# A change to a kernel

A Trainium2 kernel in Tile. Each change is traced through the code before it is run; then its result is given, and at the end why.

## The inputs

From the reference program:

~~~python
D_MODEL = 1024
BATCH = 1
SEQ = 512
DEPTH = 2
GRID_W = 64
CTX_LEN = 256
MIX_W = D_MODEL
DA_HEAD_DIM = 64
DA_W = MIX_W // 2
DA_HEADS = DA_W // (2 * DA_HEAD_DIM)
FN_W = MIX_W - DA_W
FN_GROUPS = 4
FN_GW = FN_W // FN_GROUPS
Q_BLOCK = 128
ROPE_THETA = 10000.0
ROPE_AXIS_DIM = DA_HEAD_DIM // 2
HY_FILTER_EMB = 33
HY_FILTER_HIDDEN = 64
HY_DECAY_TARGET = 1e-2
HY_FAST_DECAY = 0.3
HY_SLOW_DECAY = 1.5
FFN_HIDDEN = ((8 * D_MODEL // 3 + 127) // 128) * 128
N_MOD = 6
LN_EPS = 1e-5
F32 = jnp.float32
kernel_name = 'hybrid_diffattn_fnet_hyena_convffn_dit'
~~~

The reference program's inputs, by name, type and shape:

~~~text
x: float32 [1, 512, 1024]
c: float32 [1, 1024]
ctx: float32 [1, 256, 1024]
c_ctx: float32 [1024]
mod_w: float32 [2, 1024, 6144]
mod_b: float32 [2, 6144]
ln1_g: float32 [2, 1024]
ln1_b: float32 [2, 1024]
ln2_g: float32 [2, 1024]
ln2_b: float32 [2, 1024]
ffn_w_in: float32 [2, 1024, 5632]
ffn_conv_w: float32 [2, 3, 5632]
ffn_conv_b: float32 [2, 5632]
ffn_w_out: float32 [2, 2816, 1024]
da_w_in: float32 [1, 1024, 2048]
da_w_out: float32 [1, 1024, 1024]
da_lam_q1: float32 [1, 64]
da_lam_k1: float32 [1, 64]
da_lam_q2: float32 [1, 64]
da_lam_k2: float32 [1, 64]
da_subln_g: float32 [1, 128]
hy_w_in: float32 [1, 1024, 3072]
hy_conv_w: float32 [1, 3, 3072]
hy_conv_b: float32 [1, 3072]
hy_f_w1: float32 [1, 33, 64]
hy_f_b1: float32 [1, 64]
hy_f_w2: float32 [1, 64, 64]
hy_f_b2: float32 [1, 64]
hy_f_w3: float32 [1, 64, 64]
hy_f_b3: float32 [1, 64]
hy_f_freq: float32 [1, 64]
hy_f_w4: float32 [1, 64, 2048]
hy_d: float32 [1, 1024]
hy_w_out: float32 [1, 1024, 1024]
~~~

## The kernel

This version passes the check below. Parts that the changes do not touch are left out, as marked.

~~~python
import math
from contextlib import ExitStack
import numpy as np
import concourse.bass as bass
import concourse.tile as tile
from concourse import mybir
from concourse.masks import make_identity
F32 = mybir.dt.float32
F32R = mybir.dt.float32r
AF = mybir.ActivationFunctionType
ALU = mybir.AluOpType
AX = mybir.AxisListType
PSUM = bass.MemoryType.PSUM
DRAM = bass.MemoryType.DRAM
D = 1024
L = 512
LC = 256
KD = D // 128
FH = 2816
NF = FH // 128
NH = 4
EPS = 1e-5
ALPHA = 4.0**0.25
LAM0 = 0.2
POST = 0.8
TWO_PI = 2.0 * math.pi
MAGIC = 12582912.0
# ... lines 28 to 30 left out
def r12(a):
    u = np.ascontiguousarray(a, np.float32).view(np.uint32)
    u = (u + np.uint32(0x7FF) + ((u >> np.uint32(12)) & np.uint32(1))) & np.uint32(0xFFFFF000)
    return u.view(np.float32)
def parts(a):
    a = np.asarray(a, np.float64)
    hi = r12(a.astype(np.float32))
    lo = r12((a - hi.astype(np.float64)).astype(np.float32))
    return np.stack([hi, lo])
# ... lines 40 to 93 left out
def layouts(I):
    A = {}
# ... lines 96 to 140 left out
class Trunk:
    WB = 4
    EARLY = 2
    PROG = "fAhAAfAxAAxAAhmxfMfnnfffnffftctctctc"
    SPOTS = "s1rrrrrr"
    def __init__(self, tc, I, out, dbg=None):
        self.tc, self.nc, self.I, self.out, self.dbg = tc, tc.nc, I, out, dbg or {}
    def dump(self, name, ap):
        if name in self.dbg:
            self.nc.sync.dma_start(self.dbg[name], ap)
    def pool(self, name, bufs=1, **kw):
        return self.tc.tile_pool(name=name, bufs=bufs, reuse_waits="tile", **kw)
    def bank(self, tag, bufs, name, n=1):
        shape = [128, 512] if n == 1 else [128, n, 512]
        return self.ps.tile(shape, F32, tag=tag, bufs=bufs, name=name)
    def h_tiles(self, name):
        return tuple(
            Halves([self.H.tile([128, 4, L], F32R, tag=f"h{x}{i}", name=f"{name}{x}{i}") for i in range(2)])
            for x in "hl"
        )
    def raw(self, src, name):
        t = self.W.tile([128, 2048], F32, tag="raw", bufs=3, name=name)
        self.nc.sync.dma_start(t if len(src.shape) == 2 else t.rearrange("p (k d) -> p k d", k=2), src)
        return t
    def constant(self, pool, src, shape, name, **kw):
        ts = []
        for i in range(2):
            t = pool.tile(shape, F32R, name=f"{name}{i}", **kw)
            self.nc.gpsimd.dma_start(t, src[i])
            ts.append(t)
        return ts
    def sub(self, lo, src, hi, eng="dve"):
        e = self.nc.vector if eng == "dve" else self.nc.gpsimd
        e.tensor_tensor(lo, src, hi.bitcast(F32), op=ALU.subtract)
    def split(self, hi, lo, src, eng="dve"):
        self.nc.scalar.copy(hi, src)
        self.sub(lo, src, hi, eng)
    def wtile(self, tag, shape, name):
        n = self.turn.get(tag, 0)
        self.turn[tag] = n + 1
        n %= sum(b for _, b in self.rings)
        for pool, bufs in self.rings:
            if n < bufs:
                return pool.tile(shape, F32R, tag=tag, bufs=bufs, name=name)
            n -= bufs
    def wsplit(self, raw, name, take=(None, None)):
        hs, ls = [], []
        for i in range(2):
            h, l = ((take[i] or self.wtile)(f"w{x}", [128, 1024], f"{name}{x}{i}") for x in "hl")
            self.split(h, l, raw[:, i * 1024 : (i + 1) * 1024])
            hs.append(h)
            ls.append(l)
        return hs, ls
    def mm3(self, ps, lh, ll, rh, rl, first=True, last=True):
        mm = self.nc.tensor.matmul
        mm(ps, ll, rh, start=first, stop=False, skip_group_check=True)
        mm(ps, lh, rl, start=False, stop=False, skip_group_check=True)
        mm(ps, lh, rh, start=False, stop=last, skip_group_check=True)
    def proj(self, outs, w):
        hs, ls = w
        for k in range(KD):
            for ps, col, th, tl, cols in outs:
                o = (k % 4) * 256 + col * 128
                self.mm3(
                    ps, hs[k // 4][:, o : o + 128], ls[k // 4][:, o : o + 128], th[:, k, cols], tl[:, k, cols],
                    k == 0, k == KD - 1,
                )
    def tiny(self, tag, n):
        t = self.sm.tile([128, n], F32, tag=tag, bufs=2, name=tag)
        return [t[:, i : i + 1] for i in range(n)]
    def rstd(self, r, var, eps, scale=1.0):
        nc = self.nc
        nc.scalar.activation(r, var, AF.Sqrt, bias=eps, scale=scale)
        nc.vector.reciprocal(r, r)
    def mod_jobs(self, l, piece):
        nc = self.nc
        acc = self.cst.tile([128, D], F32, tag="acc", name=f"acc{l}{piece}")
        nc.gpsimd.memset(acc, 0.0)
        nc.sync.dma_start(acc[0:1], self.I["modb"][l : l + 1, piece * D : (piece + 1) * D])
        for k in range(0, KD, 2):
            w = self.raw(self.I["modw"][l, piece, k : k + 2].rearrange("k p d -> p k d"), f"mw{l}{piece}{k}")
            for i in range(2):
                c = self.cT[:, k + i, 0:1]
                nc.vector.scalar_tensor_tensor(acc, w[:, i * D : (i + 1) * D], c, acc, op0=ALU.mult, op1=ALU.add)
            yield
        for _ in range(2):
            yield
        if piece in (2, 5):
            g = self.cst.tile([128, D], F32, tag="gate", name=f"g{l}{piece}")
            for h in range(2):
                ps = self.spare(f"pmr{h}")
                hs = slice(h * 512, (h + 1) * 512)
                nc.tensor.matmul(ps, self.ones, acc[:, hs], start=True, stop=True)
                nc.scalar.copy(g[:, hs], ps)
            self.mods[l, piece, 0] = g
        else:
            ps = self.spare("pmf")
            for m in range(KD):
                nc.tensor.matmul(
                    ps[:, 2 * m : 2 * m + 2], acc[:, m * 128 : (m + 1) * 128], self.ones[:, 0:2], start=True,
                    stop=True, skip_group_check=True,
                )
            m = self.mod_tile(l, piece, 0)
            nc.vector.tensor_scalar(m, ps[:, 0:16:2], 1.0 if piece in (1, 4) else 0.0, None, op0=ALU.add)
            self.mods[l, piece, 0] = m
        yield
    def mod_queue(self, pieces):
        for l, piece in pieces:
            yield from self.mod_jobs(l, piece)
    def mod_step(self, n=1):
        for _ in range(n):
            next(self.modq, None)
    def mod(self, l, piece):
        while (l, piece, 0) not in self.mods:
            next(self.modq)
        return self.mods[l, piece, 0]
    def mod_tile(self, l, piece, s):
        return self.cst.tile([128, KD], F32, tag=f"mod{piece}{s}", name=f"mod{l}{piece}{s}")
    def ln_rows(self, l, which, scale):
        rows = []
        for i in range(2):
            t = self.rows.tile([128, D], F32, tag=f"row{i}", name=f"ln{l}{which}{i}")
            self.nc.sync.dma_start(t, self.I["ln"][l, 2 * which + i : 2 * which + i + 1].broadcast_to((128, D)))
            if scale != 1.0:
                self.nc.gpsimd.tensor_scalar(t, t, scale, 0.0, op0=ALU.mult, op1=ALU.add)
            rows.append(t)
        return rows
    def run(self):
        nc, tc, I = self.nc, self.tc, self.I
        with ExitStack() as es:
            enter = es.enter_context
            self.cst = enter(tc.tile_pool(name="cst", bufs=1))
            self.sm = enter(tc.tile_pool(name="sm", bufs=1))
            self.W = enter(tc.tile_pool(name="W", bufs=1))
            self.rings, self.turn = [(self.W, self.WB)], {}
            self.H = enter(tc.tile_pool(name="H", bufs=1))
            self.dr = enter(tc.tile_pool(name="dr", bufs=1, space=DRAM))
            self.mods = {}
            self.modq = self.mod_queue([(0, 2), (0, 4), (0, 3)])
            hp = enter_pool(self.pool("hc", side="right"))
            ch = hp.pool.tile([128, KD, LC], F32R, name="ch")
            cl = hp.pool.tile([128, KD, LC], F32R, name="cl")
            with tc.tile_pool(name="ps0", bufs=1, space=PSUM) as self.ps:
                fp = enter_pool(self.pool("filt", side="right"))
                self.setup()
                with self.pool("start") as sp:
                    th, tl = self.start(sp, fp.pool, ch, cl)
                fp.close()
            mp = enter_pool(self.pool("mT"))
            mT = mp.pool.tile([128, 8, L], F32, name="mT")
            with self.pool("ps1", space=PSUM) as self.ps:
                self.spare = lambda name: self.bank("pj", 2, name)
                with self.pool("att") as self.p:
                    fp = self.attention(th, tl, ch, cl, mT, hp)
                fp.close()
            wp = enter_pool(self.pool("W2", side="right"))
            self.rings.append((wp.pool, 1))
            xp = enter_pool(self.pool("X0", side="right"))
            xs = self.x_tiles(xp.pool, [I["x"][t * 128 : (t + 1) * 128] for t in range(4)], ALPHA)
            pp = enter_pool(self.pool("ps2", space=PSUM))
            self.ps = pp.pool
            self.spare = lambda name: self.bank("big", 4, name, 2)[:, 0]
            with self.pool("tmp1", 4) as self.tmp, self.pool("rows1") as self.rows:
                th, tl = self.h_tiles("f0")
                self.mixed(0, mT, I["dao"], xs, th, tl)
            mp.close()
            self.modq = self.mod_queue([(0, 5), (1, 1), (1, 0)])
            th, tl = self.ffn(0, xs, th, tl, "m1")
            xd = self.dr.tile([4, 128, D], F32, name="xd")
            for t in range(4):
                nc.sync.dma_start(xd[t], xs[t])
            xp.close()
            self.modq = self.mod_queue([(1, 2), (1, 4), (1, 3)])
            vp = enter_pool(self.pool("yx"))
            y = vp.pool.tile([128, KD, L], F32, name="yx")
            with self.pool("hy") as p:
                pp = self.hyena(p, th, tl, y, pp)
            pp.close()
            xp = enter_pool(self.pool("X1", side="right"))
            xs = self.x_tiles(xp.pool, [xd[t] for t in range(4)], 1.0)
            pp = enter_pool(self.pool("ps4", space=PSUM))
            self.ps = pp.pool
            self.spare = lambda name: self.bank("big", 4, name, 2)[:, 0]
            with self.pool("tmp2", 4) as self.tmp, self.pool("rows2") as self.rows:
                th, tl = self.h_tiles("f1")
                self.mixed(1, y, I["hyo"], xs, th, tl)
            vp.close()
            self.modq = self.mod_queue([(1, 5)])
            self.ffn(1, xs, th, tl, None)
            xp.close()
            pp.close()
            wp.close()
    def x_tiles(self, pool, srcs, scale):
        xs = []
        for t, s in enumerate(srcs):
            x = pool.tile([128, D], F32, tag=f"x{t}", name=f"x{t}")
            self.nc.sync.dma_start(x, s)
            if scale != 1.0:
                self.nc.gpsimd.tensor_scalar(x, x, scale, 0.0, op0=ALU.mult, op1=ALU.add)
            xs.append(x)
        return xs
    def setup(self):
        nc, I = self.nc, self.I
        c16 = self.sm.tile([16, 128], F32, name="c16")
        nc.sync.dma_start(c16, I["cc"])
        self.pp = self.cst.tile([128, I["pp"].shape[1]], F32, name="pp")
        nc.scalar.dma_start(self.pp, I["pp"])
        self.ident = self.cst.tile([128, 128], F32, name="ident")
        make_identity(nc, self.ident)
        self.ones = self.cst.tile([128, 128], F32, name="ones")
        nc.vector.memset(self.ones, 1.0)
        self.eps = self.cst.tile([128, 2], F32, name="eps")
        nc.vector.memset(self.eps[:, 0:1], EPS)
        nc.vector.memset(self.eps[:, 1:2], EPS * ALPHA * ALPHA)
        nc.scalar.activation(c16, c16, AF.Silu)
        ps = self.bank("po", 1, "pc")
        nc.tensor.transpose(ps[:, 0:16], c16, self.ident[0:16, 0:16])
        self.cT = self.cst.tile([128, KD, 2], F32, name="cT")
        nc.vector.tensor_copy(self.cT, ps[:, 0:16].rearrange("p (s k) -> p k s", s=2))
    def start(self, p, fp, ch, cl):
        nc, I = self.nc, self.I
        fh, fl = self.h_tiles("flt")
        xn, mw = [], {}
        def load_mods(piece, k, pool, tag, bufs, n):
            w = pool.tile([128, n, D], F32, tag=tag, bufs=bufs, name=f"mw0{piece}{k}")
            nc.sync.dma_start(w, I["modw"][0, piece, k : k + n].rearrange("k p d -> p k d"))
            for i in range(n):
                mw[piece, k + i] = w[:, i]
        def load_x(i):
            src, ntok = (I["ctx"], 0) if i == 0 else (I["x"], 256 * (i - 1))
            xn.append(p.tile([128, 2, D], F32, tag=f"xn{i}", name=f"xin{i}"))
            nc.sync.dma_start(xn[i], src[ntok : ntok + 256].rearrange("(t p) d -> p t d", p=128))
        def norm(i):
            for t in range(2):
                x = xn[i][:, t]
                st = self.sm.tile([128, 2, 8], F32, tag=f"st{t}", bufs=2, name=f"st{i}{t}")
                for s in range(2):
                    nc.vector.bn_stats(st[:, s, 0:6], x[:, s * 512 : (s + 1) * 512])
                mu, var, r = (st[:, 0, 6:7], st[:, 0, 7:8], st[:, 1, 6:7])
                nc.vector.bn_aggr(st[:, 0, 6:8], st[:, :, 0:6])
                self.rstd(r, var, self.eps[:, 0:1])
                nc.vector.tensor_scalar(x, x, mu, r, op0=ALU.subtract, op1=ALU.mult)
        def mods(piece):
            ps = self.bank("pm", 1, f"pm{piece}", 2)
            for k in range(KD):
                w = mw[piece, k]
                for h in range(2):
                    nc.tensor.matmul(
                        ps[0:2, h], self.cT[:, k], w[:, h * 512 : (h + 1) * 512], start=(k == 0), stop=(k == KD - 1)
                    )
                yield
            m2 = p.tile([2, 2, 512], F32, tag="m2", name=f"m2{piece}")
            nc.scalar.copy(m2, ps[0:2])
            pt = self.bank("po", 1, f"pmt{piece}")
            for m in range(KD):
                nc.tensor.transpose(
                    pt[:, 2 * m : 2 * m + 2], m2[:, m // 4, (m % 4) * 128 : (m % 4 + 1) * 128], self.ident[0:2, 0:2]
                )
            for s in range(2):
                m = self.mod_tile(0, piece, s)
                o = MODB0 + piece * 8
                nc.vector.tensor_tensor(m, pt[:, s:16:2], self.pp[:, o : o + 8], op=ALU.add)
                if piece == 1:
                    nc.vector.tensor_scalar(m, m, 1.0, None, op0=ALU.add)
                self.mods[0, piece, s] = m
        def step(g, n):
            for _ in range(n):
                next(g, None)
        m0, m1, f = mods(0), mods(1), self.filters(p, fp, fh, fl)
        head = self.filter_head(fp)
        th, tl = self.h_tiles("m0")
        def fill(i, hi, lo):
            for k in range(KD):
                ks = slice(k * 128, (k + 1) * 128)
                sc, sh = (self.mods[0, x, 1 - i][:, k : k + 1] for x in (1, 0))
                n = L if i else LC
                pt = self.bank("sc", 5, "pt")[:, 0:n]
                for t in range(n // 128):
                    nc.tensor.transpose(pt[:, t * 128 : (t + 1) * 128], xn[i + t // 2][:, t % 2, ks], self.ident)
                f = p.tile([128, n], F32, tag=f"f{i}", bufs=2, name=f"f{i}{k}")
                if i:
                    nc.scalar.activation(f, pt, AF.Identity, scale=sc, bias=sh)
                else:
                    nc.vector.tensor_scalar(f, pt, sc, sh, op0=ALU.mult, op1=ALU.add)
                self.split(hi[:, k, :], lo[:, k, :], f)
                yield
        fx, fc = fill(1, th, tl), fill(0, ch, cl)
        spots = iter(self.SPOTS)
        nx, nm, nn = iter(range(3)), iter(range(8)), iter(range(3))
        for op in self.PROG:
            if op == "A":
                i = next(nm)
                w = next(spots)
                pool, tag, bufs = (self.W, "raw", 3) if w == "r" else (fp, "spec1", 1) if w == "s" else (p, f"xn{w}", 1)
                load_mods(i // 4, 2 * (i % 4), pool, tag, bufs, 2)
            elif op == "x":
                load_x(next(nx))
            elif op == "n":
                norm(next(nn))
            elif op == "m":
                step(m0, 9)
            elif op == "M":
                step(m1, 9)
            elif op == "h":
                step(head, 1)
            elif op == "t":
                step(fx, 2)
            elif op == "c":
                step(fc, 2)
            else:
                step(f, 1)
        return th, tl
    def sine(self, p, ps, i, out):
        nc = self.nc
        ab = p.tile([128, 2, 256], F32, tag="ev", bufs=2, name=f"sa{i}")
        a, b = ab[:, 0], ab[:, 1]
        nc.vector.tensor_scalar(a, ps, self.fb[:, i : i + 1], self.fb[:, 3:4], op0=ALU.add, op1=ALU.mult)
        nc.vector.tensor_scalar(b, a, 1.0 / TWO_PI, MAGIC, op0=ALU.mult, op1=ALU.add)
        nc.vector.tensor_scalar(b, b, -MAGIC, None, op0=ALU.add)
        for c in (C1, C2, C3):
            nc.vector.scalar_tensor_tensor(a, b, -c, a, op0=ALU.mult, op1=ALU.add)
        nc.vector.tensor_scalar(a, a, 3.1415925, -3.1415925, op0=ALU.min, op1=ALU.max)
        nc.scalar.activation(out, a, AF.Sin)
    def filter_head(self, p):
        nc, I = self.nc, self.I
        z = p.tile([66, 256], F32, tag="h", bufs=4, name="z")
        nc.sync.dma_start(z, I["k_z"])
        fw = p.tile([128, 3, 128], F32, tag="h", bufs=4, name="fw")
        nc.sync.dma_start(fw, I["fw"])
        fb = p.tile([128, 4], F32, name="fb")
        nc.sync.dma_start(fb, I["fb"])
        self.fb = fb
        yield
        cur = z
        for i in range(3):
            ps = self.bank("po", 1, "pz")[:, 0:256]
            nc.tensor.matmul(ps, fw[0:66, 0] if i == 0 else fw[:, i], cur, start=True, stop=True)
            nx = p.tile([128, 256], F32, tag="h", bufs=4, name=f"hd{i}")
            self.sine(p, ps, i, nx)
            cur = nx
        hi = p.tile([128, 256], F32R, tag="h", bufs=4, name="hdh")
        nc.scalar.copy(hi, cur)
        self.sub(cur, cur, hi)
        self.hst = p.tile([128, 2, 256], F32R, name="hst")
# ... lines 485 to 489 left out
    def filters(self, sp, p, fh, fl):
        nc, I = self.nc, self.I
        raw = p.tile([128, 2048], F32, tag="spec0", name="w4")
# ... lines 493 to 495 left out
        for i, op in enumerate((ALU.add, ALU.subtract)):
            w = sp.tile([128, D], F32, tag=f"w4{i}", name=f"w4{i}")
# ... lines 498 to 503 left out
        for i in range(2):
            spec.append(p.tile([128, 2048], F32R, tag=f"spec{i}", name=f"spec{i}"))
            nc.gpsimd.dma_start(spec[i], I["k_spec"][i])
        self.kd = self.dr.tile([4, 4, 128, 2, 256], F32, name="kd")
        self.rn = self.cst.tile([128, KD, 2], F32, name="rn")
        def load(qt):
            decs.append(p.tile([128, 4, 1, 256], F32, tag="dec", bufs=2, name=f"dec{qt}"))
            nc.sync.dma_start(decs[qt], I["k_decay"][qt])
        def parts(qt):
            o = 4 * (qt % 2)
            return (x[:, o : o + 4, :].rearrange("p t (b c) -> p t b c", b=2) for x in (fh, fl))
        def times(qt):
# ... lines 516 to 518 left out
            nacc = p.tile([128, 256], F32, tag="nacc", bufs=2, name=f"nacc{qt}")
            naccs.append(nacc)
            hh, hl = parts(qt)
            for tt in range(4):
# ... lines 523 to 527 left out
                h = p.tile([128, 2, 256], F32, tag="h", bufs=4, name=f"h{qt}{tt}")
# ... lines 529 to 541 left out
        def spectra(qt):
            hh, hl = parts(qt)
            for s, (q, o) in enumerate(((0, 3), (2, 1))):
                k2 = [p.tile([128, 2, 256], F32, tag=f"k2{i}", bufs=2, name=f"k2{qt}{s}{i}") for i in range(2)]
                for r in range(2):
# ... lines 547 to 554 left out
                    ev = p.tile([128, 256], F32, tag="ev", bufs=2, name="ev")
# ... lines 556 to 580 left out
    def attention(self, th, tl, ch, cl, mT, hp):
        nc, I, p = self.nc, self.I, self.p
        rope = p.tile([128, 2, L], F32, name="rope")
        nc.scalar.dma_start(rope, I["k_rope"])
        lam = p.tile([128, 4, 64], F32, tag="rsw", name="lam")
        nc.scalar.dma_start(lam, I["lam"].broadcast_to((128, 256)))
        nc.vector.tensor_tensor(lam[:, 0:2], lam[:, 0:2], lam[:, 2:4], op=ALU.mult)
        ls = self.sm.tile([128, 2], F32, name="ls")
        nc.vector.tensor_reduce(ls, lam[:, 0:2], axis=AX.X, op=ALU.add)
        nc.scalar.activation(ls, ls, AF.Exp)
        nlam = self.sm.tile([128, 1], F32, name="nlam")
        nc.vector.tensor_tensor(nlam, ls[:, 1:2], ls[:, 0:1], op=ALU.subtract)
        nc.vector.tensor_scalar(nlam, nlam, -LAM0, None, op0=ALU.add)
        gp = self.sm.tile([128, 1], F32, name="gp")
# ... lines 595 to 602 left out
        def fillers():
# ... lines 604 to 610 left out
            ft = p.tile([128, 2, 2, 128], F32R, tag="rsw", name="fc")
# ... lines 612 to 620 left out
        for b in range(4 * NH):
            h, t = divmod(b, 4)
            if t == 0:
                Q, K = self.split_qk(h)
# ... lines 625 to 631 left out
            last = cur
            self.mod_step(1 + b % 2)
        next(fill, None)
        if later:
# ... lines 636 to 641 left out
    def roped(self, ps, out, name):
        nc = self.nc
        s = self.p.tile([128, L], F32, tag="rsw", name=name)
        nc.vector.stream_shuffle(s, ps, [(i + 16) % 32 for i in range(32)])
        nc.vector.tensor_tensor(out, ps, self.rope[:, 0], op=ALU.mult)
        nc.vector.tensor_tensor(s, s, self.rope[:, 1], op=ALU.mult)
        nc.vector.tensor_tensor(out, out, s, op=ALU.add)
    def project_qk(self, h, ch, cl, th, tl):
# ... lines 650 to 654 left out
        q = p.tile([128, L], F32, tag="qr", name=f"qr{h}")
        self.roped(ps, q, f"q{h}")
        yield
        kf = p.tile([128, LC + L], F32, tag="kf", name=f"kf{h}")
# ... lines 659 to 666 left out
    def project_tokens(self, which, pair, srcs):
# ... lines 668 to 673 left out
        else:
            oh, ol = (p.tile([128, n, 256], F32R, tag=f"v{x}", bufs=2, name=name + x) for x in "hl")
# ... lines 676 to 689 left out
    def split_qk(self, h):
        nc, p = self.nc, self.p
        qr, kf = self.qk[h]
        Q, K = [], []
        for s in range(2):
            a, b = slice(64 * s, 64 * s + 64), slice(64 - 64 * s, 128 - 64 * s)
            qh = p.tile([128, L], F32R, tag=f"qh{s}", name=f"qh{h}{s}")
            ql = p.tile([128, L], F32R, tag=f"ql{s}", name=f"ql{h}{s}")
# ... lines 698 to 701 left out
            ks = p.tile([128, LC + L], F32R, tag=f"ks{s}", name=f"ks{h}{s}")
# ... lines 703 to 706 left out
        self.sums = self.sm.tile([128, 4], F32, tag="sums", bufs=2, name=f"sums{h}")
        return Q, K
    def softmax(self, h, t, Q, K):
        nc, p = self.nc, self.p
        LK = LC + L
# ... lines 712 to 724 left out
        for s in range(2):
            e.append(p.tile([128, LK], F32, tag=f"e{s}", bufs=2 - s, name=f"e{s}"))
# ... lines 727 to 731 left out
    def values(self, h, t, blk, e, sums, mT):
        nc, p = self.nc, self.p
        NK = (LC + L) // 128
        if t % 2 == 0:
            self.pt = [p.tile([128, NK, 256], F32R, tag=f"pt{i}", name=f"pt{h}{t}{i}") for i in range(2)]
# ... lines 737 to 751 left out
        if t == 1:
            self.sq = p.tile([128, L], F32, tag="sq", name=f"sq{h}")
# ... lines 754 to 769 left out
    def scale_heads(self, h, sums, mT):
        nc = self.nc
        pr = self.bank("pj", 2, "pr")
        for t in range(4):
            nc.tensor.matmul(
                pr[:, t * 128 : (t + 1) * 128], sums[:, t : t + 1].broadcast_to((128, 128)), self.ident, start=True,
                stop=True, skip_group_check=True,
            )
        nc.vector.scalar_tensor_tensor(mT[:, h], pr, self.gp, mT[:, h], op0=ALU.mult, op1=ALU.mult)
    def fourier(self, pair, fx, fs, fc, mT):
        nc = self.nc
        ax = {}
        for g in range(2):
            pa = self.bank("pj", 2, "pa")
            for i in range(4):
                ns = slice(g * 128, (g + 1) * 128)
                self.mm3(pa, fx[0][:, i, ns], fx[1][:, i, ns], fs[0][:, i], fs[1][:, i], i == 0, i == 3)
            ax[g] = self.wtile("wl", [128, 2, L], f"ax{g}")
            self.split(ax[g][:, 0], ax[g][:, 1], pa)
        yield
        for g in range(2):
            f = mT[:, NH + 2 * pair + g]
            hi, lo = ax[g][:, 0], ax[g][:, 1]
            pr = self.bank("pj", 2, "pr")
            self.mm3(pr[:, 0:258], fc[0][:, 0], fc[1][:, 0], hi[:, 0:258], lo[:, 0:258])
            nc.scalar.copy(f[:, 0:257], pr[:, 0:257])
            pi = self.bank("pj", 2, "pi")
            self.mm3(pi[:, 0:256], fc[0][:, 1], fc[1][:, 1], hi[:, 256:512], lo[:, 256:512])
            nc.vector.tensor_tensor(f[:, 511:256:-1], f[:, 1:256], pi[:, 1:256], op=ALU.add)
            nc.vector.tensor_tensor(f[:, 1:256], f[:, 1:256], pi[:, 1:256], op=ALU.subtract)
        yield
    def ahead(self, srcs, name, th, tl):
        ws = [self.wsplit(self.raw(src, f"{name}{j}"), f"{name}{j}") for j, src in enumerate(srcs)]
        yield
        self.begun = [self.bank("big", 4, "pf", 2) for _ in srcs]
        for c, cols in enumerate((slice(0, 256), slice(256, 512))):
            for j, (w, ps) in enumerate(zip(ws, self.begun)):
                for i in range(2):
                    self.proj([(ps[:, i, cols], i, th, tl, cols)], w)
                if j == c == 0:
                    yield
        yield
    def out_stage(self, l, which, src, wsrc, xs, th, tl, tail, shared, spare, nxt):
        nc = self.nc
        final = nxt is None
        lng, lnb = self.ln_rows(l, which, 1.0 if final else ALPHA)
        n = 2 * wsrc.shape[0]
        gate = self.mod(l, 5 if which else 2)
        py = [self.bank("big", 4, f"py{t}", 2) for t in range(4)]
        ops = []
        def finish(t):
            self.norm_tile(l, which, t, py[t], xs[t], junk, lng, lnb, th, tl)
            if nxt and t % 2:
                next(nxt)
        order = range(n) if which or l else [4, 5, 6, 7, 0, 1, 2, 3]
        def accumulate(t, k):
            sh, sl, wh, wl = ops[k]
            ts = slice(t * 128, (t + 1) * 128)
            for i, (a, b) in enumerate(((sl, wh), (sh, wl), (sh, wh))):
                for h in range(2):
                    nc.tensor.matmul(
                        py[t][:, h], a[:, ts], b[:, h * 512 : (h + 1) * 512], start=(k == 0 and i == 0),
                        stop=(k == n - 1 and i == 2), skip_group_check=True,
                    )
        for i, k in enumerate(order):
            name = f"wo{l}{which}{k}"
            if i % 2 == 0:
                w = self.raw(wsrc[k // 2], name)
                for j in range(2):
                    ws = slice(j * D, (j + 1) * D)
                    nc.gpsimd.tensor_tensor(w[:, ws], w[:, ws], gate, op=ALU.mult)
                wh, wl = self.wsplit(w, name, [spare if i + j >= n - shared[0] else None for j in range(2)])
            if i >= n - shared[1]:
                s = spare("s", [128, 2, L], name + "s")
                sh, sl = s[:, 0], s[:, 1]
            else:
                sh, sl = (self.tmp.tile([128, L], F32R, tag=f"s{x}", bufs=3, name=f"s{x}") for x in "hl")
            self.split(sh, sl, src(k))
            ops.append((sh, sl, wh[i % 2], wl[i % 2]))
            if i < n - tail:
                for t in range(4):
                    accumulate(t, i)
            if which:
                self.mod_step(1)
        if nxt:
            next(nxt)
        junk = self.cst.tile([128, 2, 512], F32, tag="acc", name=f"junk{l}{which}")
        for t in range(4):
            for i in range(n - tail, n):
                accumulate(t, i)
            if t:
                finish(t - 1)
        finish(3)
    def norm_tile(self, l, which, t, py, x, junk, lng, lnb, th, tl):
        nc = self.nc
        final = th is None
        e = self.eps[:, 0:1] if final else self.eps[:, 1:2]
        name = f"{l}{which}{t}"
        y = self.tmp.tile([128, D], F32, tag="tmp0", bufs=2, name="y" + name)
        s1, m1, v1, r1, s2, m2, v2, r2 = self.tiny(f"sv{t % 2}{t // 2}", 8)
        xh, yh = (a.rearrange("p (a b) -> p a b", a=2) for a in (x, y))
        nc.vector.scalar_tensor_tensor(yh, py, 1.0, xh, op0=ALU.mult, op1=ALU.add, accum_out=s1)
        nc.vector.tensor_scalar(m1, s1, -1.0 / D, None, op0=ALU.mult)
        nc.scalar.activation(junk, yh, AF.Square, bias=m1, accum_out=v1)
        self.rstd(r1, v1, self.eps[:, 0:1], 1.0 / D)
        nc.vector.scalar_tensor_tensor(x, y, m1, lng, op0=ALU.add, op1=ALU.mult)
        nc.vector.scalar_tensor_tensor(
            x, x, r1, lnb, op0=ALU.mult, op1=ALU.add, **({} if final else {"accum_out": s2})
        )
        if final:
            nc.sync.dma_start(self.out[0, t * 128 : (t + 1) * 128], x)
            return
        nl, sc, sh = (l, 4, 3) if which == 0 else (l + 1, 1, 0)
        sc, sh = self.mod(nl, sc), self.mod(nl, sh)
        nc.vector.tensor_scalar(m2, s2, -1.0 / D, None, op0=ALU.mult)
        nc.scalar.activation(y, x, AF.Square, bias=m2, accum_out=v2)
        self.rstd(r2, v2, e, 1.0 / D)
        nc.vector.tensor_tensor(m2, m2, r2, op=ALU.mult)
        nc.scalar.activation(y, x, AF.Identity, scale=r2, bias=m2)
        pt = self.bank("big", 4, "pt", 2)
        for k in range(KD):
            nc.tensor.transpose(
                pt[:, k // 4, (k % 4) * 128 : (k % 4 + 1) * 128], y[:, k * 128 : (k + 1) * 128], self.ident
            )
        ts = slice(t * 128, (t + 1) * 128)
        f = self.tmp.tile([128, KD, 128], F32, tag="tmp1", bufs=2, name="f" + name)
        for k in range(KD):
            ps = pt[:, k // 4, (k % 4) * 128 : (k % 4 + 1) * 128]
            a, b = sc[:, k : k + 1], sh[:, k : k + 1]
            if k // 4:
                nc.vector.tensor_scalar(f[:, k], ps, a, b, op0=ALU.mult, op1=ALU.add)
            else:
                nc.scalar.activation(f[:, k], ps, AF.Identity, scale=a, bias=b)
        for a in (slice(0, 4), slice(4, 8)):
            self.split(th[:, a, ts], tl[:, a, ts], f[:, a])
    def mixed(self, l, m, wsrc, xs, th, tl):
        with self.pool(f"W3{l}") as pool:
            spare = lambda tag, shape, name, dt=F32R: pool.tile(shape, dt, tag="w3", bufs=7, name=name)
            g = self.ahead([self.I["ffi"][l, j] for j in range(self.EARLY)], f"wi{l}", th, tl)
            self.out_stage(l, 0, lambda k: m[:, k], wsrc, xs, th, tl, 4, (3, 1), spare, g)
    def conv(self, ps, col, out):
        nc = self.nc
        w = self.pp[:, col : col + 4]
        nc.scalar.activation(out, ps, AF.Identity, scale=w[:, 1:2], bias=w[:, 3:4])
        nc.vector.scalar_tensor_tensor(out[:, 1:], ps[:, : L - 1], w[:, 0:1], out[:, 1:], op0=ALU.mult, op1=ALU.add)
        nc.vector.scalar_tensor_tensor(
            out[:, : L - 1], ps[:, 1:], w[:, 2:3], out[:, : L - 1], op0=ALU.mult, op1=ALU.add
        )
    def ffn(self, l, xs, th, tl, nxt):
        nc, I = self.nc, self.I
        with self.pool(f"hid{l}") as hp, self.pool(f"tmpf{l}", 4) as self.tmp, self.pool(f"rowsf{l}") as self.rows:
            spare = lambda tag, shape, name, dt=F32R: hp.tile(shape, dt, tag="hid", bufs=NF // 2, name=name)
            hid = [spare("hid", [128, 2, L], f"hid{l}{j}", F32) for j in range(NF // 2)]
            for j in range(NF):
                if j < self.EARLY:
                    ps = self.begun[j]
                else:
                    w = self.wsplit(self.raw(I["ffi"][l, j], f"wi{l}{j}"), f"wi{l}{j}")
                    ps = self.bank("big", 4, "pf", 2)
                    for i in range(2):
                        self.proj([(ps[:, i], i, th, tl, slice(0, L))], w)
                u = self.tmp.tile([128, 2, L], F32, tag=f"tmp{j % 2}", bufs=2, name="u")
                for i in range(2):
                    self.conv(ps[:, i], FCV0 + (l * 2 * NF + i * NF + j) * 4, u[:, i])
                nc.scalar.activation(u[:, 0], u[:, 0], AF.Gelu)
                nc.gpsimd.tensor_tensor(hid[j // 2][:, j % 2], u[:, 0], u[:, 1], op=ALU.mult)
                if j >= 6:
                    self.mod_step(1 + j % 2 if l == 0 else 1)
            src = lambda k: hid[k // 2][:, k % 2]
            th, tl, g = None, None, None
            if nxt:
                th, tl = self.h_tiles(nxt)
                g = self.ahead([I["hyxv"][j] for j in range(2)], "wv", th, tl)
            self.out_stage(l, 1, src, I["ffo"][l], xs, th, tl, 5, (4, 2), spare, g)
            return th, tl
    def hyena(self, p, th, tl, y, pp):
        nc, I = self.nc, self.I
        fw = self.constant(p, I["k_fwd"], [128, 2048], "fw")
        iv = self.constant(p, I["k_inv"], [128, 8, 256], "iv")
        al = slice(0, L)
        def project(qt):
            v = p.tile([128, 2, L], F32, tag="v", bufs=2, name=f"v{qt}")
            pmh = p.tile([128, 4, 256], F32R, tag="pmh", name=f"pmh{qt}")
            pml = p.tile([128, 4, 256], F32R, tag="pml", name=f"pml{qt}")
            for jj in range(2):
                j = 2 * qt + jj
                if qt:
                    w = self.wsplit(self.raw(I["hyxv"][j], f"wv{j}"), f"wv{j}")
                    ps = [self.bank("px", 4, "px") for _ in range(2)]
                else:
                    ps = [self.begun[j][:, i] for i in range(2)]
                u = p.tile([128, L], F32, tag="u", name="u")
                for i in range(2):
                    if qt:
                        self.proj([(ps[i], i, th, tl, al)], w)
                    self.conv(ps[i], HCV0 + (8 * (i + 1) + j) * 4, v[:, jj] if i else u)
                    self.mod_step(1)
                nc.gpsimd.tensor_tensor(v[:, jj], v[:, jj], u, op=ALU.mult)
                f = p.tile([128, 2, 256], F32, tag="f", name="f")
                rev = v[:, jj, 511:255:-1]
                nc.vector.tensor_tensor(f[:, 0], v[:, jj, 0:256], rev, op=ALU.add)
                nc.vector.tensor_tensor(f[:, 1], v[:, jj, 0:256], rev, op=ALU.subtract)
                pt = self.bank("sp", 2, "pt", 2) if qt else self.bank("big", 4, "pt", 2)
                for i in range(4):
                    nc.tensor.transpose(
                        pt[:, 0, i * 128 : (i + 1) * 128], f[:, i // 2, (i % 2) * 128 : (i % 2 + 1) * 128], self.ident
                    )
                cs = slice(jj * 128, (jj + 1) * 128)
                self.split(pmh[:, :, cs], pml[:, :, cs], pt[:, 0].rearrange("p (a b) -> p a b", a=4))
            return v, pmh, pml
        def spectra(qt, v, pmh, pml):
            yh = p.tile([128, 8, 256], F32R, tag="yh", name=f"yh{qt}")
            yl = p.tile([128, 8, 256], F32R, tag="yl", name=f"yl{qt}")
            for q in range(4):
                kk = p.tile([128, 2, 256], F32, tag="kk", bufs=2, name="kk")
                nc.sync.dma_start(kk, self.kd[qt, q])
                ps = self.bank("sp", 2, "puw", 2)[:, :, 0:256]
                for uw in range(2):
                    pm = 2 * (uw ^ (q // 2))
                    for kt in range(2):
                        c0 = ((kt * 4 + q) * 2 + uw) * 128
                        self.mm3(
                            ps[:, uw], fw[0][:, c0 : c0 + 128], fw[1][:, c0 : c0 + 128], pmh[:, pm + kt],
                            pml[:, pm + kt], kt == 0, kt == 1,
                        )
                a = p.tile([128, 2, 256], F32, tag="ya", name="ya")
                b = p.tile([128, 2, 256], F32, tag="yb", name="yb")
                nc.vector.tensor_tensor(a, ps, kk[:, 0:1].broadcast_to((128, 2, 256)), op=ALU.mult)
                nc.vector.tensor_tensor(b, ps, kk[:, 1:2].broadcast_to((128, 2, 256)), op=ALU.mult)
                nc.gpsimd.tensor_tensor(a[:, 0], a[:, 0], b[:, 1], op=ALU.add)
                nc.gpsimd.tensor_tensor(a[:, 1], a[:, 1], b[:, 0], op=ALU.subtract)
                self.split(yh[:, 2 * q : 2 * q + 2], yl[:, 2 * q : 2 * q + 2], a)
            return qt, v, yh, yl
        def gates(qt):
            w = self.wsplit(self.raw(I["hyx0"][qt], f"wx{qt}"), f"wx{qt}")
            big = None if qt else self.bank("big", 4, "px", 2)
            for i in range(2):
                ps = self.bank("px", 4, "px") if qt else big[:, i]
                self.proj([(ps, i, th, tl, al)], w)
                self.conv(ps, HCV0 + (2 * qt + i) * 4, y[:, 2 * qt + i])
                self.mod_step(1)
        def invert(qt, v, yh, yl):
            for jj in range(2):
                j = 2 * qt + jj
                js = slice(jj * 128, (jj + 1) * 128)
                ps = self.bank("sp", 2, "psd", 2)
                for sd in range(2):
                    for q in range(4):
                        yi = 2 * q + ((q // 2) ^ sd)
                        self.mm3(
                            ps[:, sd, 0:256], yh[:, yi, js], yl[:, yi, js], iv[0][:, yi], iv[1][:, yi], q == 0, q == 3
                        )
                o = p.tile([128, L], F32, tag="o", name="o")
                sm = p.tile([128, 256], F32, tag="sm", name="sm")
                nc.scalar.mul(sm, ps[:, 0, 0:256], self.rn[:, j, 0:1])
                dd = ps[:, 1, 0:256]
                nc.vector.scalar_tensor_tensor(o[:, 0:256], dd, self.rn[:, j, 0:1], sm, op0=ALU.mult, op1=ALU.add)
                nc.vector.scalar_tensor_tensor(
                    o[:, 511:255:-1], dd, self.rn[:, j, 1:2], sm, op0=ALU.mult, op1=ALU.add
                )
                self.dump(f"yc{j}", o)
                dj = self.pp[:, HD0 + j : HD0 + j + 1]
                nc.vector.scalar_tensor_tensor(o, v[:, jj], dj, o, op0=ALU.mult, op1=ALU.add)
                nc.gpsimd.tensor_tensor(y[:, j], o, y[:, j], op=ALU.mult)
        last = None
        for qt in range(4):
            if qt == 0:
                gates(qt)
            part = project(qt)
            if last:
                invert(*last)
            else:
                pp.close()
                pp = enter_pool(self.pool("ps3", space=PSUM))
                self.ps = pp.pool
                self.spare = lambda name: self.bank("sp", 2, name, 2)[:, 0]
            last = spectra(qt, *part)
            if qt:
                gates(qt)
        invert(*last)
        return pp
class Halves:
    def __init__(self, tiles):
        self.tiles = tiles
    def __getitem__(self, at):
        p, k, *rest = at
        if isinstance(k, slice):
            return self.tiles[k.start // 4][(p, slice(None), *rest)]
        return self.tiles[k // 4][(p, k % 4, *rest)]
class enter_pool:
    def __init__(self, cm):
        self.cm = cm
        self.pool = cm.__enter__()
    def close(self):
        self.cm.__exit__(None, None, None)
def kernel(**inputs):
    import concourse.bacc as bacc
    from concourse.bass_utils import run_bass_kernel_spmd
    nc = bacc.Bacc("TRN2", target_bir_lowering=False, num_devices=1)
    arrays, aps = {}, {}
    given = layouts({k: np.asarray(v) for k, v in inputs.items()})
    for name, a in {**given, **shape_constants()}.items():
        arrays["in_" + name] = np.ascontiguousarray(a)
        aps[name] = nc.dram_tensor("in_" + name, a.shape, mybir.dt.from_np(a.dtype), kind="ExternalInput").ap()
    out = nc.dram_tensor("out", (1, L, D), F32, kind="ExternalOutput").ap()
    with tile.TileContext(nc) as tc:
        Trunk(tc, aps, out).run()
    return run_bass_kernel_spmd(nc, [arrays], core_ids=[0]).results[0]["out"]
~~~

## The check

Each version is built for the chip and then run in the instruction-level simulator with its race detector on. The run must end, and the outputs must be finite and agree with the reference within bounds. A version can fail by a data race, a semaphore race, a deadlock, NaN or inf, wrong values, a read of memory that it has not written, or a refusal by the build. The simulator fills memory that was never written with NaN and refuses most reads of bytes that still belong to an earlier tile. Tile gives a tile its slot at its first write; tiles of one tag take their slots in the order in which the code first writes them, while other ready work may be reordered; a deadlock over slots is found when the kernel is built. The race detector takes semaphore waits and drains, with what follows from them, as order. Queue order serves between TensorE's matmuls and transposes, except in the row-tile case below; on another engine it does not order a compute instruction's write after an earlier compute instruction's read, whatever the distance. It also counts as data races, when nothing orders them, two engines on one PSUM bank and 32-partition quadrant, reads included; two matmuls from different row tiles of one tiling mode into one bank and quadrant; and two Pool instructions in which different Q7 cores both read or both write the same 16 partitions, the cores being counted from each operand's start partition. A wait on an engine's compute instruction covers its earlier compute instructions. Most reads of SBUF or PSUM bytes last written under another tensor's name are refused, padding included.

## Change 1, to the kernel above

~~~diff
--- before.py
+++ after.py
@@ -304,13 +304,13 @@
                 th, tl = self.h_tiles("f0")
                 self.mixed(0, mT, I["dao"], xs, th, tl)
             mp.close()
-            self.modq = self.mod_queue([(0, 5), (1, 1), (1, 0)])
+            self.modq = self.mod_queue([(0, 5), (1, 1), (1, 0), (1, 4), (1, 3)])
             th, tl = self.ffn(0, xs, th, tl, "m1")
             xd = self.dr.tile([4, 128, D], F32, name="xd")
             for t in range(4):
                 nc.sync.dma_start(xd[t], xs[t])
             xp.close()
-            self.modq = self.mod_queue([(1, 2), (1, 4), (1, 3)])
+            self.modq = self.mod_queue([(1, 2)])
             vp = enter_pool(self.pool("yx"))
             y = vp.pool.tile([128, KD, L], F32, name="yx")
             with self.pool("hy") as p:
~~~

### Trace

1. Hunk 1 appends `(1, 4), (1, 3)` to the queue drained during `ffn(0, ...)`. The buffers touched are `acc`, `raw`, `mod40`, `mod30` and whatever `self.spare` returns, here half 0 of a `big` PSUM tile. Hunk 2 leaves only `(1, 2)` for the hyena phase, which touches `acc`, `raw`, `gate` and that phase's spare bank.

2. Is each value still made before its reader? `(1, 4)` and `(1, 3)` are read by `norm_tile` in `mixed(1, ...)`. The older holders of `mod40` and `mod30`, the layer 0 values, are read last by `norm_tile(0, 0, ...)` in `mixed(0, ...)`, traced before `ffn(0)`. Tag reuse therefore falls after the last old reader. In hunk 2, `(1, 2)` is read through `gate` in `out_stage(1, 0, ...)`, and `self.mod` would finish it there anyway. No value is lost.

3. When does each piece run? `mod_jobs` yields four times in the `k` loop, twice idle and once at the end, so a piece costs seven steps. In `ffn`, `self.mod_step(1 + j % 2 if l == 0 else 1)` runs for j = 6 to 21: eight trips of 1 and eight of 2, total 24. The old three pieces need 21 and finish inside that loop. The new five need 35. Steps 22, 23 and 24 start `(1, 4)`: raw tiles k = 0, 2, 4. Eleven steps spill into `out_stage`, where `if which: self.mod_step(1)` gives one step per trip.

4. Run of those trips, with `src` covering NF = 22 rows (the shape of `ffo` comes from `layouts`, left out; `hid` supplies 22 rows):
   - i = 0: step 25 loads `mw14` k = 6.
   - i = 1 and 2: idle yields.
   - i = 3: step 28 calls `self.spare("pmf")` and writes it by matmul.
   - i = 4 to 7: steps 29 to 32 load the four `(1, 3)` raws.
   - i = 10: step 35 calls `spare` for `(1, 3)`.

5. What is free in PSUM at i = 3? The spare is `self.bank("big", 4, name, 2)[:, 0]`: four slots of two banks, all 8 banks. `py = [self.bank("big", 4, f"py{t}", 2) for t in range(4)]` is first written at i = 0, since `i < n - tail` is 0 < 17 and `accumulate(t, 0)` runs for t = 0 to 3. All four slots are held. The first to free is `py[0]`, after `nc.vector.scalar_tensor_tensor(yh, py, 1.0, xh, ...)` in `finish(0)`, which needs `accumulate(0, i)` for every i to 21.

6. Could that merely delay `pmf`, with other matmuls reordered past it? Its result is not needed until `mixed(1)`, and `py[0]` is released before `junk` is touched, so on PSUM alone a delay is conceivable. The other tags decide.

7. `acc` has one slot. The `(1, 4)` `acc` is read by the `pmf` matmuls, so it stays held until `py[0]` is released. The `(1, 3)` step at i = 4 begins with `nc.gpsimd.memset(acc, 0.0)` on a new `acc` tile, which must wait for that release.

8. `raw` has `bufs=3`, shared by `mw` and `wo` loads. The `(1, 3)` raws can be filled by DMA, but each is released only after `scalar_tensor_tensor(acc, w..., c, acc, ...)`, which needs the blocked `acc`. In order: i = 4 wo4, then mw k0 (held); i = 5 mw k2 (held); i = 6 wo6 in the third slot, released after its split, then mw k4 (held). Three slots are now stuck. mw k6 (i = 7) and wo8 (i = 8) cannot be written, and first writes of a tag keep code order, so wo8 cannot pass.

9. The cycle closes: wo8 waits for a raw slot, the raw waits for the new `acc`, that waits for the `pmf` matmuls, they wait for `py[0]`, and `py[0]` waits for `accumulate(0, 8)`, whose weights come from wo8. Reordering ready work does not break it, since every link is a slot or a data dependence. If TensorE does not pass the blocked `pmf`, the cycle is shorter still.

10. Did the earlier queue avoid this? Its 21 steps end before `py` is first written, and for l = 1 one piece takes 7 of 16 steps. The steps inside `out_stage` were then empty.

11. SBUF shapes do not grow and operand kinds are unchanged. The slot cycle is met on every schedule and is found when the kernel is built, so the forecast is a deadlock.

Verdict before the run: it deadlocks (chance of passing: 3 in 100).

### Result

The version deadlocked.

~~~text
DeadlockException: Deadlock detected!
Tile acc13_5385 (needed by I-5386, InstMemset from kernel.py::218) is waiting for a slot of tag 'acc' of pool 'cst' (bufs=1); all of that tag's slots are held by acc14_5097.
Tile pmf_5334 (needed by I-5335, InstMatmult from kernel.py::239) is waiting for a slot of tag 'big' of pool 'ps2' (bufs=4); all of that tag's slots are held by py0_5190, py1_5191, py2_5192, py3_5193.
Tile mw136_5496 (needed by I-5497, InstDMACopy from kernel.py::163) is waiting for a slot of tag 'raw' of pool 'W' (bufs=3); all of that tag's slots are held by mw130_5388, mw132_5420, mw134_5464.
Tile sh_5619 (needed by I-5621, InstTensorCopy from kernel.py::176) is waiting for a slot of tag 'sh' (without tag= or offset=, a tile's tag is its name) of pool 'tmpf0' (bufs=3); all of that tag's slots are held by sh_5512, sh_5540, sh_5580.
If the tiles on a line above must be live at the same time, raise bufs= for their tag or give some of them another tag.
  line 1075, in kernel: with tile.TileContext(nc) as tc:
~~~

## Trying a fix

Steps 5, 7 and 8 found it: `py0_5190` to `py3_5193` hold `big` against `pmf_5334`, `acc14_5097` blocks `acc13_5385`, and `mw130_5388`, `mw132_5420` and `mw134_5464` fill `raw` before `mw136_5496`. All 35 steps must finish before `out_stage`.

~~~diff
--- before.py
+++ after.py
@@ -934,6 +934,6 @@
                 nc.scalar.activation(u[:, 0], u[:, 0], AF.Gelu)
                 nc.gpsimd.tensor_tensor(hid[j // 2][:, j % 2], u[:, 0], u[:, 1], op=ALU.mult)
-                if j >= 6:
-                    self.mod_step(1 + j % 2 if l == 0 else 1)
+                if j >= (4 if l == 0 else 6):
+                    self.mod_step(2 if l == 0 else 1)
             src = lambda k: hid[k // 2][:, k % 2]
             th, tl, g = None, None, None
~~~

Trips j = 4 to 21 now give 18 * 2 = 36 steps against 35, so all five pieces are done before `py` is written. Both `begun` tiles have had their last reader by j = 1, so each spare waits only for earlier code. Layer 1 keeps its pace and no tile grows. The remaining risk is a miscounted yield or denser use of `raw` and `big`, neither of which appears to close a cycle. Chance of passing: 93 in 100.

The patched version passed the check.

The run confirms that the build ends, with outputs in bounds; the patched version was not run on a chip. It cures the fault and keeps both pieces in the queue of `ffn(0, ...)`, giving up no part of the change and adding no order. The margin is one step, 36 against 35, and nothing steps the queue between the loop and the trips of `out_stage`, so one more piece would again reach `out_stage`. Finishing all 35 steps first is sufficient, but it is not shown to be necessary, as the try's "must" would have it: what closes the cycle is a spare step followed by the `acc` and `raw` steps of a further piece. Layer 1 needed no mending.

## Why change 1 failed

The case rests on the slot rule of the check: a tile waits while all slots of its tag are held, and a wait that closes on itself is found when the kernel is built. Before the change, the layer 0 loop emptied its queue before `py` was written, so `self.mod_step(1)` in `out_stage` had nothing to run. The patch restores that order by starting at j = 4 with two steps a trip.

On a chip. The build stops while the instructions are being ordered, so no program exists and nothing reaches a chip.

The trace in hindsight. The forecast was right, and by the real cause: steps 4, 5 and 7 to 9 name the waits for `pmf`, `acc` and `raw`. The `sh` line, which they do not foretell, fits the same stall. Step 10 holds too: 24 steps cover the earlier 21, and the 16 of layer 1 cover one piece of 7. Step 4 took 22 rows from `hid`, with the layout of `ffo` left out; nothing in the message contradicts it. The message settles step 6: delaying `pmf` does not save the build. The patched version agrees, since it changes only when the steps run.

To carry over. When work is added to a queue that is stepped from several loops, count its steps against the steps each loop gives, and check any step that needs a PSUM slot while all slots of that tag are held. It deadlocks if the work that releases those slots waits for the step, directly or through other tags such as `acc` and `raw`; otherwise the step is only delayed.
